# A change to a kernel

A Trainium2 kernel in raw Bass. Each change is traced through the code before it is run; then its result is given, and at the end why.

## The inputs

From the reference program:

~~~python
D_MODEL = 1024
BATCH = 1
SEQ = 256
DEPTH = 1
N_META = 16
POOL_WIDTH = D_MODEL // 2
POOL_WINDOWS = (2, 4, 8, 16)
POOL_GROUP = POOL_WIDTH // len(POOL_WINDOWS)
N_HEADS = 8
HEAD_DIM = 64
ATTN_WIDTH = N_HEADS * HEAD_DIM
Q_BLOCK = 128
RMS_EPS = 1e-6
IN_SIZES = (POOL_WIDTH, POOL_WIDTH, ATTN_WIDTH, ATTN_WIDTH, ATTN_WIDTH, ATTN_WIDTH, N_HEADS, D_MODEL, D_MODEL)
N_IN = 2 * POOL_WIDTH + 4 * ATTN_WIDTH + N_HEADS + 2 * D_MODEL
DEPTH_2 = 2
CHUNK = 64
EPS = 1e-6
N_A_LAYERS = DEPTH_2 // 2
N_B_LAYERS = DEPTH_2 - N_A_LAYERS
A_HEADS = 6
A_HEAD_DIM = 128
A_WIDTH = A_HEADS * A_HEAD_DIM
CONV_K = 4
B_HEADS = 6
QK_NOPE = 128
QK_ROPE = 64
V_HEAD = 128
Q_LORA = 256
KV_LORA = 256
B_WIDTH = B_HEADS * V_HEAD
ROPE_THETA = 10000.0
N_MEM = 256
MEM_HEADS = 4
MEM_HEAD_DIM = 64
MEM_WIDTH = MEM_HEADS * MEM_HEAD_DIM
D_FF = 2816
MIX_WIDTH = A_WIDTH + MEM_WIDTH
A_IN = 4 * A_WIDTH + 2 * A_HEADS + MEM_WIDTH
B_IN = Q_LORA + MEM_WIDTH
_drawn_inputs = setup_inputs
def setup_inputs(seed=0):
    out = dict(first_inputs(seed))
    for name, value in second_inputs(seed + 1).items():
        if name != "x":
            out[name + "_2"] = value
    return out
def setup_inputs(seed=0):
    import zlib
    import numpy as np
    out = dict(_drawn_inputs(seed))
    spreads = {}
    factors = {'norm_g': 4.756,
     'ffn1_norm_2': 4.481,
     'mix_norm_2': 3.507,
     'ffn2_norm_2': 5.605,
     'mem_norm_2': 8.0,
     'a_out_norm_2': 5.469,
     'b_q_norm_2': 8.0,
     'kv_in_norm_2': 8.0,
     'kv_lat_norm_2': 8.0,
     'final_norm_2': 2.814}
    for name, (base, spread) in spreads.items():
        noise = np.random.default_rng([zlib.crc32(name.encode()), seed]).standard_normal(out[name].shape)
        drawn = base * np.exp(spread * noise) if base else spread * noise
        out[name] = __import__('jax').numpy.asarray(drawn.astype(out[name].dtype))
    for name, factor in factors.items():
        out[name] = (out[name] * factor).astype(out[name].dtype)
    return out
~~~

## The kernel

This version passes the check below. Parts that the changes do not touch are left out, as marked.

~~~python
from contextlib import ExitStack
import numpy as np
import concourse.bass as bass
from concourse import mybir
F32 = mybir.dt.float32
F32R = mybir.dt.float32r
I32 = mybir.dt.int32
ALU = mybir.AluOpType
ACT = mybir.ActivationFunctionType
AX = mybir.AxisListType
P = 128
D = 1024
KC = D // P
SEQ = 256
# ... lines 15 to 19 left out
DH, DK = 6, 128
MEMH = 4
# ... lines 22 to 99 left out
STORES = (slice(0, 4), slice(4, 6), slice(6, 8))
FORGET, MEM_A, MEM_B, MLA, HEADS = 0, 8, 12, 16, 22
# ... lines 102 to 105 left out
SCALE = {"forget": HD1 ** -0.5, "mem_a": 64 ** -0.5, "mem_b": 64 ** -0.5, "mla": (128 + 64) ** -0.5}
def kind(a):
    return "forget" if a < MEM_A else "mem_a" if a < MEM_B else "mem_b" if a < MLA else "mla"
# ... lines 109 to 112 left out
def program(nc, dram, out):
    with ExitStack() as ctx:
        def place(name, at, shape, dtype=F32):
            return (nc.alloc_sbuf_tensor_at(name, list(shape), dtype, offset=at),
                    (at + int(np.prod(shape[1:])) * 4 + 31) // 32 * 32)
        x, at = place("x", (nc.sbuf_base + 31) // 32 * 32, [P, KC, SEQ])
        xg, at = place("xg", at, [P, 2, KC, TOK], F32R)
        xg_hi, xg_lo = xg[:, 0], xg[:, 1]
        at_raw = at
        raw, at = place("raw", at, [P, RAW, 2, UNIT])
        w_hi, at = place("w_hi", at, [P, RING, UNIT], F32R)
        w_lo, at = place("w_lo", at, [P, RING, UNIT], F32R)
        acc, at = place("acc", at, [P, TOK])
        sq, at = place("sq", at, [P, 2, TOK])
        root, at = place("root", at, [P, TOK])
        rstd, at = place("rstd", at, [P, TOK])
        rstd_mem, at = place("rstd_mem", at, [P, SEQ])
        par, at = place("par", at, [P, N_PARAM])
        const, at = place("const", at, [P, N_CONST])
        mem_k, at = place("mem_k", at, [P, 2, 2, SEQ])
        mem_v, at = place("mem_v", at, [P, 2, 2, SEQ])
        scaled, _ = place("scaled", at - 4 * 4 * 2 * SEQ, [P, KC, SEQ])
        cos, at = place("cos", at, [P, SEQ])
        sin, at = place("sin", at, [P, SEQ])
        small, at = place("small", at, [P, 96])
        free0 = at
        h_both, at = place("h_both", free0, [P, 2, FT, SEQ], F32R)
        h_hi, h_lo = h_both[:, 0], h_both[:, 1]
        mix_end = at
        spread_r, _ = place("spread_r", at, [P, 2, P])
        gate_n, at = place("gate_n", at, [P, 2, SEQ])
        gate_s, at = place("gate_s", at, [P, 2, SEQ])
        hid, at_kv = place("hid", at, [P, 2, SEQ])
        xk_hi, at = place("xk_hi", at_kv, [P, KC, SEQ], F32R)
        xk_lo, at = place("xk_lo", at, [P, KC, SEQ], F32R)
        assert at <= nc.sbuf_usable_end
        c_kv, at = place("c_kv", free0 + 10 * 4 * SEQ, [P, 2, SEQ])
        c_hi, at = place("c_hi", at, [P, 2, SEQ], F32R)
        c_lo, at = place("c_lo", at, [P, 2, SEQ], F32R)
        rot_k, at = place("rot_k", at, [P, 2, SEQ])
# ... lines 153 to 158 stand in the diff
        v1, at = place("v1", at, [P, 2, 4, 192])
        v_meta, at = place("v_meta", at, [P, 512])
        v_turn, at = place("v_turn", at, [P, 64])
        s_meta, at = place("s_meta", at, [P, 2, P])
        pt1, at = place("pt1", at, [P, 640])
        z_attn, at_z = place("z_attn", at, [P, 4, SEQ])
        turns4, _ = place("turns4", at, [P, 4, SEQ])
        z_pool, at_u = place("z_pool", at_z, [P, 4, SEQ])
        u1, at = place("u1", at_u, [P, 4, TOK])
        pooled, at_g = place("pooled", at, [P, 4, SEQ])
        gates, at_m = place("gates", at_g, [P, KC, 2, SEQ])
        mem_x, at_y = place("mem_x", at_m, [P, KC, SEQ])
        y1, at = place("y1", at_y, [P, 4, SEQ])
        assert at <= nc.sbuf_usable_end
        x0, at = place("x0", at_g, [P, KC, TOK])
        wf = par[:, 0:184]
        wf_hi, at = place("wf_hi", at, [P, 184], F32R)
        wf_lo, at = place("wf_lo", at, [P, 184], F32R)
        assert at <= at_m
        s1, at = place("s1", at_g, [P, 8, N_MASK1])
        pool_tmp, at = place("pool_tmp", at, [P, 2, TOK])
        assert at <= at_m
        sq_in, _ = place("sq_in", at_m, [P, KC, TOK])
        cb, at = place("cb", at_m, [P, 8, TOK])
        bias, at = place("bias", at, [P, 2, N_MASK1])
        assert at <= nc.sbuf_usable_end
        lf, at = place("lf", at_z, [8, SEQ + META])
        lf2, at = place("lf2", at, [8, SEQ + META])
        c8, at = place("c8", at, [8, TOK])
        assert at <= at_u
        pos, at = place("pos", at_u, [P, SEQ], I32)
        ang, at = place("ang", at, [P, SEQ])
        turn, at = place("turn", at, [P, SEQ])
        assert at <= at_u + 4 * 4 * TOK
        pool_hi, at = place("pool_hi", free0, [P, 4, SEQ], F32R)
        pool_lo, at = place("pool_lo", at, [P, 4, SEQ], F32R)
        assert at <= at_k1
        y_hi, at = place("y_hi", at_u, [P, 8, SEQ], F32R)
        assert at <= at_g
        y_lo, at = place("y_lo", at_k1, [P, 8, SEQ], F32R)
        mem_hi, at = place("mem_hi", at_g, [P, KC, SEQ], F32R)
        mem_lo, at = place("mem_lo", at, [P, KC, SEQ], F32R)
        gated, at = place("gated", at_z, [P, 2, 512])
        merged, at = place("merged", at_y, [P, 2, SEQ])
        kqv, at = place("kqv", free0, [P, 18, SEQ])
        gate_a, at = place("gate_a", at, [P, DH, SEQ])
        qm_a, at_w = place("qm_a", at, [P, 2, SEQ])
        cx, at = place("cx", at_w, [P, 2, SEQ + 4])
        cy, at = place("cy", at, [P, 2, SEQ])
        csq, at_b = place("csq", at, [P, 4, SEQ])
        inv_x, at = place("inv_x", at_w, [P, GROUPS, 3, P])
        inv_c, at = place("inv_c", at, [P, GROUPS, 3, P])
        rhs1, at_l = place("rhs1", at_w, [P, DH, P])
        vn1, at_l = place("vn1", at_l, [P, DH, P])
        assert max(at, at_l) <= at_b
        ba, at_c = place("ba", at_b, [38, SEQ])
        cols, at_s = place("cols", at_c, [P, 256])
        sp1, at = place("sp1", at_s, [38, SEQ])
        sp2, at = place("sp2", at, [38, SEQ])
        om_a, _ = place("om_a", at_s, [P, 2, SEQ])
        spread, at_d = place("spread", at, [P, DH, SEQ])
        p_a, at_p = place("p_a", at, [P, 2, 512])
        pt_a, at_p = place("pt_a", at_p, [P, 512])
        assert at_p <= at_d
        dec, at = place("dec", at_d, [P, DH, SEQ])
        at_n = at + DH * SEQ * 4
        inv_f, at = place("inv_f", at_d, [P, GROUPS, 3, P])
        inv_d, at = place("inv_d", at, [P, GROUPS, 3, P])
        d_t, at = place("d_t", at, [P, DH, 2, P])
        assert at <= at_n
        o_t, _ = place("o_t", at_d, [P, 2, DH, P])
        n_lo, at_a = place("n_lo", at_n, [P, DH, 2, P])
        state, at = place("state", at_n, [P, DH, P])
        vn0, at = place("vn0", at, [P, DH, P])
        a_t, at = place("a_t", at_a, [P, 2 * DH, P])
        assert at <= nc.sbuf_usable_end
        wba, at = place("wba", at_a, [P, 394])
        wba_hi, at = place("wba_hi", at, [P, 394], F32R)
        wba_lo, at = place("wba_lo", at, [P, 394], F32R)
        assert at <= nc.sbuf_usable_end
# ... lines 239 to 244 stand in the diff
        lat_hi, at = place("lat_hi", at, [P, 2, SEQ], F32R)
        lat_lo, at = place("lat_lo", at, [P, 2, SEQ], F32R)
        rot_s, at_s = place("rot_s", at, [P, 3, SEQ])
        qsq, _ = place("qsq", at, [P, 2, SEQ])
        cat_lo_b, at = place("cat_lo_b", at_s, [P, 8, SEQ], F32R)
        s_b, at = place("s_b", at, [P, 2, 512])
        pt_b, at = place("pt_b", at, [P, 512])
        qm_b, at = place("qm_b", at, [P, MEMH, SEQ])
        sq_b, _ = place("sq_b", at, [P, KC, SEQ])
        q_nope, at = place("q_nope", at, [P, 6, SEQ])
        q_rope, at = place("q_rope", at, [P, 3, SEQ])
        q_raw, _ = place("q_raw", at, [P, 3, SEQ])
        cat_hi_b, at = place("cat_hi_b", at, [P, 8, SEQ], F32R)
        assert at <= mix_end
        eps_c, one_c, half_c = small[:, 0:1], small[:, 1:2], small[:, 2:3]
        rc1, rcm = small[:, 4:7], small[:, 8:10]
        row_max, neg_max = small[:, 12:16], small[:, 16:20]
        row_sum, row_inv = small[:, 20:24], small[:, 24:28]
        q_var_c, q_scale, q_neg = small[:, 40:42], small[:, 42:44], small[:, 44:46]
        ba_col = cols[:, 0:76].rearrange("p (c r) -> p c r", c=2)
# ... lines 265 to 272 left out
        side = [ctx.enter_context(nc.psum_tensor(f"side{i}", [P, 512], F32)) for i in range(4)]
        def sem(name):
            return ctx.enter_context(nc.semaphore(name))
# ... lines 276 to 285 left out
        qsq_ready, q_summed, q_var, q_scaled, cleared, pair_done, raw_copied = (
            sem(n) for n in ("qsq_ready", "q_summed", "q_var", "q_scaled", "cleared", "pair_done", "raw_copied"))
# ... lines 288 to 296 left out
        probs_ready, pt_ready, pt_copied = sem("probs_ready"), sem("pt_ready"), sem("pt_copied")
        heads_done, o_copied = sem("heads_done"), sem("o_copied")
        q_cleared, v_cleared, c_out, c_in = sem("q_cleared"), sem("v_cleared"), sem("c_out"), sem("c_in")
        bias_ready, meta_done = sem("bias_ready"), sem("meta_done")
        v_out, v_in, v_meta_ready = sem("v_out"), sem("v_in"), sem("v_meta_ready")
        s_meta_ready = sem("s_meta_ready")
        pooled_ready, pool_hi_ready, pool_split = sem("pooled_ready"), sem("pool_hi_ready"), sem("pool_split")
        pool_taken = sem("pool_taken")
        act_z, y_done, y_hi_ready, y_split = sem("act_z"), sem("y_done"), sem("y_hi_ready"), sem("y_split")
        sum_done, merged_hi, merged_split = sem("sum_done"), sem("merged_hi"), sem("merged_split")
        x_new, half_added = sem("x_new"), sem("half_added")
        ang_ready, trig = sem("ang_ready"), sem("trig")
        silu_ready, hid_ready, h_hi_ready, h_ready = (
            sem("silu_ready"), sem("hid_ready"), sem("h_hi_ready"), sem("h_ready"))
        low_half, normed = sem("low_half"), sem("normed")
        conv0, conv_done, csilu, csq_ready, csum = (
            sem("conv0"), sem("conv_done"), sem("csilu"), sem("csq_ready"), sem("csum"))
        gate_silu, tap_done = sem("gate_silu"), sem("tap_done")
        ba_act, ba_dve, ba_t, col_act = (sem(n) for n in ("ba_act", "ba_dve", "ba_t", "col_act"))
        gram, decay_ready, n_ready, a_masked = (
            sem(n) for n in ("gram", "decay_ready", "n_ready", "a_masked"))
# ... lines 318 to 323 stand in the diff
        c_masked, x_ready, x_copied, joined, f_copied, first_ready, turned, second_ready = (
            sem(n) for n in ("c_masked", "x_ready", "x_copied", "joined", "f_copied", "first_ready", "turned",
                             "second_ready"))
        c_first, triangles_in, q_decayed = sem("c_first"), sem("triangles_in"), sem("q_decayed")
        rec_pe, rec_act, rec_dve = sem("rec_pe"), sem("rec_act"), sem("rec_dve")
        o_squared, o_summed, o_early, o_turned, o_gated = (
            sem(n) for n in ("o_squared", "o_summed", "o_early", "o_turned", "o_gated"))
        cat_hi_ready, cat_ready = sem("cat_hi_ready"), sem("cat_ready")
        lat_done, lat_hi_ready, lat_ready = sem("lat_done"), sem("lat_hi_ready"), sem("lat_ready")
        rope_ready = sem("rope_ready")
        scaled_ready, out_ready, stored = sem("scaled_ready"), sem("out_ready"), sem("stored")
        spread_ready, rows_ready = sem("spread_ready"), sem("rows_ready")
        ident = const[:, K_ID:K_ID + P]
        ones = const[:, K_ONE:K_ONE + P]
        rot = const[:, K_ROT:K_ROT + P]
        causal = const[:, K_CAUS:K_CAUS + P]
        def gain(name, m):
            return par[:, GAIN[name] + m:GAIN[name] + m + 1] if isinstance(m, int) else \
                par[:, bass.ds(m + GAIN[name], 1)]
        def piece(tensor, u, b, n=1):
            return tensor[:, u % RING, b * P:(b + n) * P]
        def score_parts(a):
            if kind(a) == "forget":
                return s1[:, a, :], (0, 144), (144, 272)
            if kind(a) == "mla":
                return s_b[:, a % 2, :], (0, 128), (128, 256)
            return (p_a if kind(a) == "mem_a" else s_b)[:, a % 2, :], (0, 256), (256, 256)
        def key_blocks(a):
            if kind(a) == "forget":
                return [(META, P, 0, side[1], 0, 0), (META + P, P, 1, side[1], 256, 256)]
            second = 1 if kind(a) == "mla" else 0
            return [(0, P, 0, side[1], 0, 0), (P, P, second, side[1], 256, 256)]
        def probs_t(a):
            return {"forget": pt1, "mem_a": pt_a}.get(kind(a), pt_b)
        def first_half(which):
            return 2 * FT * FFNS.index(which) - (2 * FFN_FIRST["b1"] if which == "b1" else 0) \
# ... lines 360 to 365 stand in the diff
            return side[g // 2][:, g % 2 * SEQ:(g % 2 + 1) * SEQ]
        def turned_bank(j):
            return (side[0], side[3], side[1])[j]
        def gram_bank(h):
            return (side[3], side[1], side[0])[h % 3]
        def packed(g):
            return main[3 - 3 * g]
        def product(g):
            return side[2 * g]
        def turn_bank(g):
            return side[3 - 2 * g]
        def by_three(bank):
            return bank[:, 0:3 * P].rearrange("p (h n) -> p h n", h=3)
        def heads_of(g):
            return slice(3 * g, 3 * g + 3)
        def triangle(level):
            return triangles[(level - 1) // 3][:, (level - 1) % 3, :].unsqueeze(1).to_broadcast([P, 3, P])
        def level_mask(level):
            mask = const[:, K_LEV + level * P:K_LEV + (level + 1) * P] if level < LEVELS - 1 else triangles[2][:, 1, :]
            return mask.unsqueeze(1).to_broadcast([P, 3, P])
        rec = (main[1], main[2], main[3], main[0])
# ... lines 387 to 395 left out
        def _(sp):
# ... lines 397 to 411 left out
            for j in range(2):
                half = slice(KC // 2 * j, KC // 2 * (j + 1))
# ... lines 414 to 432 left out
        def _(act):
# ... lines 434 to 438 left out
            def split_hi(u, off=0):
# ... lines 440 to 445 left out
                act.activation(w_hi[:, u % RING, 0:n], raw[:, s % RAW, u % 2, 0:n],
                               ACT.Copy).then_inc(hi_ready, 1)
# ... lines 448 to 455 left out
            def scale_hi(dst, src, g):
                act.activation(dst, src, ACT.Copy, scale=g).then_inc(xh_ready, 1)
            def root_of(name, n, width=D):
# ... lines 459 to 461 left out
                act.activation(root[:, 0:n], side[3][:, 0:n], ACT.Sqrt, bias=eps_c,
                               scale=1.0 / width).then_inc(root_ready, 1)
            def exps(a):
# ... lines 465 to 469 left out
                for t, (c, n) in enumerate(parts):
                    i = 2 * (a % 2) + t
                    act.activation(buf[:, c:c + n], src[:, c:c + n], ACT.Exp, bias=neg_max[:, i:i + 1],
                                   scale=q_scale[:, t:t + 1] if kind(a) == "mla" else SCALE[kind(a)], accum_out=row_sum[:, i:i + 1]).then_inc(exp_ready, 1)
            def copy_pt(a):
# ... lines 475 to 478 left out
                act.activation(probs_t(a)[:, 0:n], side[1][:, 0:n], ACT.Copy).then_inc(pt_copied, 1)
# ... lines 480 to 484 left out
            for k in range(KC):
                act.wait_ge(x0_in[k // (KC // 2)], 16)
                scale_hi(xg_hi[:, k, :], x0[:, k, :], gain("in1", k))
                if k == 0:
                    act.activation(wf_hi[:, :], wf, ACT.Copy).then_inc(small_hi, 1)
            act.wait_ge(first_in, 16)
            for i in range(2):
                half = slice(i * KC * P // 2, (i + 1) * KC * P // 2)
                act.activation(w_hi[:, 0, half], raw[:, 0, 0, half], ACT.Copy).then_inc((half_hi, hi_ready)[i], 1)
            for u in range(1, RING + 2):
                if u < 3:
                    rows = slice((u - 1) * KC // 2, u * KC // 2)
# ... lines 497 to 500 left out
            for u in range(40):
# ... lines 502 to 509 left out
                if u == POOL_AT:
                    act.wait_ge(pool_taken, 4)
                    act.activation(y_hi[:, 0:4, :], y1[:, :, :], ACT.Copy).then_inc(y_hi_ready, 1)
# ... lines 513 to 537 left out
                if u == 22:
                    act.wait_ge(pt_ready, 9)
                    act.activation(pt1[:, 384:640], side[1][:, 0:256], ACT.Copy).then_inc(pt_copied, 1)
                    act.wait_ge(scores_ready, 8)
                    act.dma_start(mem_x[:, :, :], dram["mem"]).then_inc(mem_in, 16)
                if u == 23:
                    act.wait_ge(pooled_ready, 4)
                    act.activation(pool_hi[:, :, :], pooled[:, :, :], ACT.Copy).then_inc(pool_hi_ready, 1)
# ... lines 546 to 551 left out
                if u == 27:
                    act.wait_ge(y_done, 1)
                    act.activation(y_hi[:, 4:8, :], y1[:, :, :], ACT.Copy).then_inc(y_hi_ready, 1)
# ... lines 555 to 565 left out
            for m in range(KC):
                act.wait_ge(sum_done, m + 1)
                act.activation(xg_hi[:, m, 0:SEQ], merged[:, m % 2, :], ACT.Copy).then_inc(merged_hi, 1)
# ... lines 569 to 583 left out
            def residual(m, t, c, name, i, per):
# ... lines 585 to 589 left out
                if name == "kv":
                    act.activation(xk_hi[:, row, :], x[:, row, :], ACT.Copy, scale=gain("kv", row))\
                       .then_inc(xk_half, 1)
                square(x[:, row, :], SEQ, c + m)
            def ffn(which):
# ... lines 595 to 602 left out
                def take_low(dst, n, i):
                    act.wait_ge(unit_used, u0 + n + 1 + i * 8)
                    act.activation(dst, main[(t0 + n) % 4][:, SEQ:2 * SEQ], ACT.Copy).then_inc(low_half, 1)
                def up(t, i=0):
# ... lines 607 to 623 left out
                    act.activation(h_hi[:, row, :], hid[:, t % 2, :], ACT.Copy).then_inc(h_hi_ready, 1)
# ... lines 625 to 641 left out
                else:
                    act.activation(root[:, 0:1], one_c, ACT.Sqrt, bias=eps_c)
                    for m in range(KC):
                        slot(u0 + 2 * m)
                        residual(m, FIRST_TILE["down_" + which], SQ0[then], then, 0, 0)
                        act.activation(scaled[:, m, :], x[:, m, :], ACT.Copy, scale=gain("end2", m)).then_inc(scaled_ready, 1)
# ... lines 648 to 657 left out
            act.activation(wba_hi[:, :], wba[:, :], ACT.Copy).then_inc(small_hi, 1)
            for t in range(26):
                if t < 25:
                    slot(u0 + t)
                if t < 18:
# ... lines 663 to 665 left out
                    act.activation(cy[:, t % 2, :], cx[:, t % 2, 3:3 + SEQ], ACT.Copy,
# ... lines 667 to 670 left out
                if 1 <= t <= 12:
                    act.wait_ge(csilu, t)
                    if t > 4:
                        act.wait_ge(csum, t - 4)
# ... lines 675 to 680 left out
                    act.activation(small[32:38, 30:31], par[32:38, C_ALOG:C_ALOG + 1], ACT.Exp).then_inc(ba_act, 1)
                    link(act.activation(sp2[32:38, :], sp2[32:38, :], ACT.Exp, scale=-1.0))
                    act.activation(sp2[32:38, :], sp2[32:38, :], ACT.Ln, bias=one_c[32:38, :]).then_inc(ba_act, 1)
                if t == 7:
                    act.wait_ge(ba_dve, 2)
                    act.dma_start(delta_rows, ba[32:38, :]).then_inc(rows_out, 16)
                if t == 8:
                    act.wait_ge(rows_out, 16)
                    act.dma_start(spread[:, :, :], delta_rows.rearrange("h n -> (h n)").partition_broadcast(P)
                                  .rearrange("p (h n) -> p h n", h=DH)).then_inc(spread_in, 16)
                if 11 <= t < 14:
                    if t == 11:
                        act.wait_ge(spread_in, 16)
                        act.wait_ge(col_copied, 3)
                    for h in (2 * t - 22, 2 * t - 21):
                        for c in range(2):
                            ins = act.activation(dec[:, h, c * P:(c + 1) * P], spread[:, h, c * P:(c + 1) * P],
                                                 ACT.Abs, bias=g_col[:, c, h:h + 1], scale=-1.0)
                    if t == 13:
                        link(ins)
                if t == 13:
# ... lines 702 to 707 stand in the diff
                    act.wait_ge(act_chain, local[0])
                    act.wait_ge(col_act, 1)
                    for i in range(3):
                        ins = act.activation(k_dec[j][:, i, :], side[1 + j][:, i * P:(i + 1) * P], ACT.Copy,
                                             scale=g_last[:, 3 * j + i:3 * j + i + 1])
                    ins.then_inc(kt_done, 1)
                if t == 18:
                    for g in range(GROUPS):
                        act.activation(dec[:, heads_of(g), :], dec[:, heads_of(g), :], ACT.Exp, scale=-1.0)\
                           .then_inc(decay_ready, 1)
                    act.activation(spread[:, :, P:SEQ], spread[:, :, P:SEQ], ACT.Exp).then_inc(late_ready, 1)
                if t in (20, 22, 24):
                    j = (t - 20) // 2
                    act.wait_ge(turned_v, j + 1)
                    act.wait_ge(kv_ready, 1)
                    for i in range(4):
                        h, c = 2 * j + i // 2, i % 2
                        ins = act.activation(kqv[:, 12 + h, c * P:(c + 1) * P], side[2][:, i * P:(i + 1) * P],
                                             ACT.Copy, scale=kv_scale[:, c, h:h + 1])
                    ins.then_inc(vt_done, 1)
            def copy_packed(g, level):
                act.wait_ge(first_ready, 2 * level - 1 + g)
                act.activation(inv_f[:, g, :, :], by_three(packed(g)), ACT.Copy).then_inc(f_copied, 1)
            for level in range(1, LEVELS):
                for g in range(GROUPS):
                    copy_packed(g, level)
                for g in range(GROUPS):
                    act.wait_ge(x_ready, 2 * level - 1 + g)
                    act.activation(inv_x[:, g, :, :], by_three(product(g)), ACT.Copy).then_inc(x_copied, 1)
# ... lines 737 to 739 left out
            def new_values(dst, j, seen):
                act.wait_ge(rec_pe, seen)
                act.activation(dst[:, 3 * j:3 * j + 3, :], rec[j][:, 0:3 * P], ACT.Copy).then_inc(rec_act, 1)
            def square_outputs(c, j):
                heads = slice(3 * j, 3 * j + 3)
# ... lines 745 to 769 left out
            def gate(j):
                pair = slice(2 * j, 2 * j + 2)
                act.activation(gate_a[:, pair, :], gate_a[:, pair, :], ACT.Silu).then_inc(gate_silu, 1)
            gate(0)
            act.wait_ge(o_copied, outputs_before(MEM_B))
            act.activation(cat_hi_a[:, 6:8, :], om_a[:, :, :], ACT.Copy).then_inc(cat_hi_ready, 1)
# ... lines 776 to 778 left out
            for j in range(3):
# ... lines 780 to 782 left out
                act.activation(cat_hi_a[:, 2 * j:2 * j + 2, :], gate_a[:, 2 * j:2 * j + 2, :], ACT.Copy)\
# ... lines 784 to 795 left out
            for t, tile in enumerate((FIRST_TILE["gu_b0"], FIRST_TILE["gu_b0_up"])):
# ... lines 797 to 803 left out
                act.activation(h_hi[:, t, :], hid[:, t, :], ACT.Copy).then_inc(h_hi_ready, 1)
                if t == 0:
                    act.wait_ge(lat_done, 2)
                    act.activation(c_hi[:, :, :], c_kv[:, :, :], ACT.Copy).then_inc(lat_hi_ready, 1)
            for j in range(2):
                slot(first_unit("w_knope") + j)
                if j == 0:
                    act.wait_ge(unit_used, first_unit("w_knope") + 1)
                    for h in range(3):
                        act.activation(k_nope[:, h, :], side[h][:, 0:SEQ], ACT.Copy).then_inc(k_taken, 1)
            for j in range(2):
                slot(first_unit("w_vmla") + j)
            act.activation(v_mla[:, 1, 0:512], side[0][:, :], ACT.Copy).then_inc(v_taken, 1)
            act.activation(v_mla[:, :, 512:768], side[1][:, :].rearrange("p (t n) -> p t n", t=2),
                           ACT.Copy).then_inc(v_taken, 1)
# ... lines 819 to 821 left out
            for j in range(2):
                slot(u0 + j)
                act.wait_ge(evac, FIRST_TILE["in_b"] + j + 1)
                act.activation(lat_hi[:, j, :], lat[:, j, :], ACT.Copy, scale=par[:, C_QLAT + j:C_QLAT + j + 1])\
# ... lines 826 to 829 left out
            def cat_hi(k, done):
                act.wait_ge(heads_done, done)
                act.activation(cat_hi_b[:, k, :], side[2][:, SEQ:2 * SEQ], ACT.Copy).then_inc(cat_hi_ready, 1)
# ... lines 833 to 835 left out
            for i in range(3):
                if i < 2:
                    act.wait_ge(unit_used, r0 + i + 1)
                act.activation(q_raw[:, i, :], main[(FIRST_TILE["qrope"] + i) % 4][:, 0:SEQ], ACT.Copy)\
                   .then_inc(raw_copied, 1)
            exps(MEM_B)
            slot(r0 + 1)
            exps(MEM_B + 1)
            copy_pt(MEM_B)
            slot(r0 + 2)
            exps(MEM_B + 2)
            copy_pt(MEM_B + 1)
            slot(r0 + 3)
            cat_hi(6, MEM_B + 2)
            exps(MEM_B + 3)
            copy_pt(MEM_B + 2)
            act.wait_ge(q_scaled, 1)
            exps(MLA)
            copy_pt(MEM_B + 3)
            exps(MLA + 1)
            cat_hi(7, MEM_B + 4)
# ... lines 857 to 885 left out
            act.activation(spread_r[:, 1, :], ident, ACT.Copy, scale=rstd[:, 1:2]).then_inc(spread_ready, 1)
        @block.vector
        def _(dve):
# ... lines 889 to 924 left out
            def row_maxima(a):
# ... lines 926 to 949 left out
                if kind(a) == "mla":
# ... lines 951 to 978 left out
            for i in range(2):
                half = slice(i * KC * P // 2, (i + 1) * KC * P // 2)
# ... lines 981 to 999 left out
            for u in range(40):
# ... lines 1001 to 1042 left out
                if u < 4:
# ... lines 1044 to 1046 left out
                    for i, rows in enumerate((slice(0, 64), slice(64, P))):
# ... lines 1048 to 1126 left out
            for j in range(KC):
                layer, part = j // 4, j % 4
# ... lines 1129 to 1134 left out
                if part < 2:
                    unit_done(first_unit("w_memkv") + j)
                    taken(mem_k[:, layer, part, :], t0 + j, rstd_mem[:, :]).then_inc(evac, 1)
                elif part == 3:
                    unit_done(first_unit("w_memkv") + j)
                    for i in range(2):
                        dve.tensor_scalar(mem_v[:, layer, i, :], main[(t0 + j - 1 + i) % 4][:, 0:SEQ],
# ... lines 1142 to 1280 left out
            for t in range(25):
# ... lines 1282 to 1292 left out
                else:
                    taken(qm_a[:, t - 18, :] if t < 20 else gate_a[:, t - 20, :], in_tile(t),
# ... lines 1295 to 1322 left out
                if t == 12:
                    dve.wait_ge(csum, 6)
# ... lines 1325 to 1329 left out
                if t == 16:
                    dve.wait_ge(csum, 12)
# ... lines 1332 to 1401 left out
            for j in range(2):
                heads = slice(3 * j, 3 * j + 3)
# ... lines 1404 to 1445 left out
            for t, tile in enumerate((FIRST_TILE["gu_b0"], FIRST_TILE["gu_b0_up"])):
# ... lines 1447 to 1463 left out
                if t == 0:
# ... lines 1465 to 1471 left out
                    for i, half in enumerate((slice(0, 64), slice(64, P))):
# ... lines 1473 to 1495 left out
            for j in range(2):
                unit_done(u0 + 2 + j)
                for i, half in enumerate((slice(0, 64), slice(64, P))):
# ... lines 1499 to 1503 left out
            dve.tensor_scalar(q_var_c, side[2][:, 0:2], 1.0 / (256 * SCALE["mla"] ** 2), EPS / SCALE["mla"] ** 2,
# ... lines 1505 to 1521 left out
            row_maxima(MEM_B)
            rotary(0)
            rotary(1)
            row_maxima(MEM_B + 1)
            normalise(MEM_B)
            split_lo(out0)
            queries(0)
            row_maxima(MEM_B + 2)
            normalise(MEM_B + 1)
# ... lines 1531 to 1536 left out
            normalise(MEM_B + 2)
# ... lines 1538 to 1540 left out
            row_maxima(MEM_B + 3)
            cat_lo(6, 5)
            normalise(MEM_B + 3)
# ... lines 1544 to 1605 left out
        def _(gp):
# ... lines 1607 to 1650 left out
            gp.wait_ge(mask_in, 16)
            gp.wait_ge(c_in, 16)
            for a in range(6):
                add_bias(a)
            gp.wait_ge(v_in, 16)
            gp.tensor_tensor(v_meta[:, :].rearrange("p (h n) -> p h n", h=8),
                             v_turn[:, :].unsqueeze(1).to_broadcast([P, 8, 64]),
                             const[:, K_BLK:K_BLK + 8].unsqueeze(2).to_broadcast([P, 8, 64]),
                             ALU.mult).then_inc(v_meta_ready, 1)
            pool(0)
            add_bias(6)
            pool(1)
            add_bias(7)
            pool(2)
            pool(3)
            gp.wait_ge(probs_ready, 16)
            for t in range(2):
                ins = gp.tensor_copy(s_meta[:, t, :].rearrange("p (h n) -> p h n", h=8),
                                     s1[:, :, 144 * t:144 * t + META])
            ins.then_inc(s_meta_ready, 1)
            gp.wait_ge(consts_set, 3)
# ... lines 1672 to 1677 stand in the diff
                                 causal.unsqueeze(1).to_broadcast([P, 2, P]), ALU.mult).then_inc(a_masked, 1)
            gp.wait_ge(late_ready, 1)
            gp.wait_ge(gram, DH)
            q_late = kqv[:, 6:12, P:SEQ]
            gp.tensor_tensor(q_late, q_late, spread[:, :, P:SEQ], ALU.mult).then_inc(q_decayed, 1)
            gp.wait_ge(triangles_in, 3 * 16)
            for level in range(1, LEVELS):
                for g in range(GROUPS):
                    if level == 1:
                        gp.wait_ge(second_ready, g + 1)
                        gp.wait_ge(joined, g + 1)
                    else:
                        gp.wait_ge(x_ready, 2 * (level - 1) - 1 + g)
                    gp.tensor_tensor(inv_c[:, g, :, :], n_lo[:, heads_of(g), 0, :], level_mask(level), ALU.mult)\
                      .then_inc(c_masked, 1)
            gp.wait_ge(o_summed, 1)
            gp.tensor_tensor(o_inv[:, 0, :], o_sum[:, 0, :], half[:, 0, :], ALU.pow).then_inc(o_rooted, 1)
            gp.wait_ge(o_rooted, 1)
            gp.tensor_tensor(o_t[:, 0], o_t[:, 0], o_inv[:, 0, :].unsqueeze(2).to_broadcast([P, DH, P]),
                             ALU.mult).then_inc(o_early, 1)
# ... lines 1698 to 1707 stand in the diff
        def _(pe):
            def bank_of(t, off=0):
                if t >= 4:
                    pe.wait_ge(evac, t - 3 + off)
                return main[t % 4]
            def triple(dst, a_hi, a_lo, b_hi, b_lo, first, last):
                pe.matmul(dst, a_hi, b_hi, start=first, stop=False)
                pe.matmul(dst, a_lo, b_hi, start=False, stop=False)
                return pe.matmul(dst, a_hi, b_lo, start=False, stop=last)
            def unit_begin(u, off=0):
                pe.wait_ge(lo_ready, u + 1 + off)
            def unit_end(ins):
                ins.then_inc(unit_used, 1)
            def project(u, dst, hi, lo, off=0, first=None, ready=xg_ready):
                unit_begin(u, off)
                for k in range(KC):
                    if first is not None:
                        pe.wait_ge(ready, first + k + 1)
                    ins = triple(dst, piece(w_hi, u, k), piece(w_lo, u, k), hi[:, k], lo[:, k], k == 0, k == KC - 1)
                unit_end(ins)
            xs_hi, xs_lo = xg_hi[:, :, 0:SEQ], xg_lo[:, :, 0:SEQ]
            def project_halves(u, bank, off=0, first=None):
                unit_begin(u, off)
                for k in range(KC):
                    if first is not None:
                        pe.wait_ge(xg_ready, first + k + 1)
                    pe.matmul(bank[:, :], piece(w_hi, u, k), xg[:, :, k, 0:SEQ], start=k == 0, stop=k == KC - 1,
                              skip_group_check=True)
                    ins = pe.matmul(bank[:, 0:SEQ], piece(w_lo, u, k), xs_hi[:, k], start=False, stop=k == KC - 1,
                                    skip_group_check=True)
                unit_end(ins)
            def norm_sum(name, n=SEQ):
                pe.wait_ge(acc_done, SQ0[name] + dict(NORMS)[name])
                if NORM[name] > 0:
                    pe.wait_ge(root_ready, NORM[name])
# ... lines 1743 to 1750 stand in the diff
                    pe.wait_ge(exp_ready, 2 * last + 2)
                elif last >= 0:
                    pe.wait_ge(rowmax_ready, last + 1)
                which, (_, *parts) = kind(a), score_parts(a)
                for t, (c, n) in enumerate(parts):
                    dst, q = score_bank(a)[:, c:c + n], slice(t * P, (t + 1) * P)
                    if which == "mla":
                        h = a - MLA
                        if t == 0:
                            pe.wait_ge(evac, FIRST_TILE[("qnope_first", "qnope_last")[h // 3]] + h % 3 + 1)
                        pe.matmul(dst, q_nope[:, h, q], k_nope[:, h, 0:n], start=True, stop=False)
                        ins = pe.matmul(dst, q_rope[:, h // 2, q], k_rope[:, h % 2, 0:n], start=False, stop=True)
                    elif which == "forget":
# ... lines 1764 to 1771 stand in the diff
                        ins = pe.matmul(dst, qm_b[:, h, q], mem_k[:, 1, h // 2, :], start=True, stop=True)
                ins.then_inc(scores_ready, 1)
            def turn_probs(a):
                pe.wait_ge(probs_ready, 2 * a + 2)
                if a > 0:
                    pe.wait_ge(pt_copied, copies_before(a))
                buf, *parts = score_parts(a)
                for key, keys, first, bank, col, _ in key_blocks(a):
                    for t in range(first, 2):
                        c = parts[t][0] + key
                        ins = pe.transpose(bank[0:keys, col + (t - first) * P:col + (t - first + 1) * P],
                                           buf[:, c:c + keys], ident)
                ins.then_inc(pt_ready, 1)
            def outputs(a):
                pe.wait_ge(pt_copied, copies_before(a + 1))
                which = kind(a)
                if which == "mem_a" and a % 2 == 0 and a > MEM_A:
                    pe.wait_ge(o_copied, outputs_before(a))
                if a == MEM_B:
                    pe.wait_ge(q_var, 1)
                if a == MEM_B + 2:
                    pe.wait_ge(cat_ready, 5)
# ... lines 1794 to 1810 stand in the diff
                pair, bank = a // 2, side[2 + a // 4]
                at_c = pair % 2 * SEQ
                for n, (_, _, first, _, _, col) in enumerate(key_blocks(a)):
                    ins = pe.matmul(bank[:, at_c + first * P:at_c + SEQ],
                                    v1[:, n, pair, 64 * (a % 2):64 * (a % 2) + P],
                                    pt1[:, col:col + (2 - first) * P],
                                    start=a % 4 == 0 and n == 0, stop=False, skip_group_check=True)
                ins.then_inc(heads_done, 1)
            def turn_meta():
                pe.wait_ge(pt_copied, 8)
                pe.wait_ge(s_meta_ready, 1)
                for t in range(2):
                    ins = pe.transpose(side[1][:, t * P:(t + 1) * P], s_meta[:, t, :], ident)
                ins.then_inc(pt_ready, 1)
            def meta_outputs():
                pe.wait_ge(pt_copied, 9)
                pe.wait_ge(v_meta_ready, 1)
                for pair in range(4):
                    ins = pe.matmul(side[2 + pair // 2][:, pair % 2 * SEQ:(pair % 2 + 1) * SEQ],
                                    v_meta[:, pair * P:(pair + 1) * P], pt1[:, 384:640],
                                    start=False, stop=True, skip_group_check=True)
# ... lines 1832 to 1834 left out
            for k in range(KC):
                pe.wait_ge(xg_ready, k + 1)
                w = slice(k * 8, k * 8 + P)
# ... lines 1838 to 1841 left out
            for u in range(40):
# ... lines 1843 to 1858 left out
                if 8 <= u < 12:
# ... lines 1860 to 1864 left out
                    for i, tok in enumerate((0, META, META + P)):
                        for kk in range(2):
                            k = 2 * j + kk
                            x_t = slice(tok, tok + P)
# ... lines 1869 to 1934 left out
            for layer in range(2):
                for j in range(2):
                    t = t0 + 4 * layer + j
                    project(u0 + 4 * layer + j, bank_of(t)[:, 0:SEQ], mem_hi, mem_lo, 0,
# ... lines 1939 to 1941 left out
                t = t0 + 4 * layer + 2
                banks = [bank_of(t + i) for i in range(2)]
                for j in range(2):
                    u = u0 + 4 * layer + 2 + j
                    unit_begin(u)
                    for i, bank in enumerate(banks):
                        for kk in range(4):
                            k, tok = 4 * j + kk, slice(i * P, (i + 1) * P)
# ... lines 1950 to 1952 left out
            def ffn(which):
# ... lines 1954 to 1967 left out
                with pe.Fori(0, 2) as i:
                    for m in range(4):
                        bank = bank_of(t0 + m, i * 4)
                        for j in range(2):
# ... lines 1972 to 1974 left out
                            for b in range(FT // 2):
                                k = j * (FT // 2) + b
                                pe.matmul(bank[:, :], piece(w_hi, u, b), h_both[:, :, k, :], start=k == 0,
                                          stop=k == FT - 1, skip_group_check=True)
                                ins = pe.matmul(bank[:, 0:SEQ], piece(w_lo, u, b), h_hi[:, k, :], start=False,
                                                stop=k == FT - 1, skip_group_check=True)
                            unit_end(ins)
            def mix_out(name, hi, lo, ready):
                order = sorted(range(KC), key=lambda k: ready[k])
# ... lines 1984 to 1994 left out
            chunks = (slice(0, P), slice(P, SEQ))
# ... lines 1996 to 1999 left out
            def three(dst, lhs, rhs, first=True):
                for i in range(3):
                    ins = pe.matmul(dst[:, i * P:(i + 1) * P], lhs(i), rhs(i), start=first, stop=True,
                                    skip_group_check=not first)
# ... lines 2004 to 2009 left out
            for t in range(24):
# ... lines 2011 to 2013 left out
                if t == 2:
                    bank = bank_of(BA_TILE)
                    pe.wait_ge(small_lo, 2)
                    for k in range(KC):
                        w = slice(k * 38, k * 38 + P)
# ... lines 2019 to 2021 left out
                if 4 <= t < 16:
# ... lines 2023 to 2030 left out
                    ins.then_inc(csum, 1)
# ... lines 2032 to 2220 left out
            for k in range(2):
                unit_begin(u0 + k)
                for dst, half, b, n in ((first_rows[:, :], 0, 0, 4), (side[0][:, :], 1, 0, 4),
                                        (side[1][:, 0:SEQ], 0, 4, 2), (side[1][:, SEQ:2 * SEQ], 1, 4, 2)):
                    tok = slice(half * P, (half + 1) * P)
# ... lines 2226 to 2228 left out
                    pe.matmul(dst, lhs_hi, v_hi, start=first, stop=False, skip_group_check=True)
                    pe.matmul(dst, lhs_lo, v_hi, start=False, stop=False, skip_group_check=True)
                    ins = pe.matmul(dst, lhs_hi, v_lo, start=False, stop=k == 1, skip_group_check=True)
# ... lines 2232 to 2259 left out
            def out_block(u, b, k, m):
                first, last = k == OUT_ROWS[0] and m % 2 == 0, k == OUT_LAST[-1]
                pe.matmul(out_tile[m], piece(w_hi, u, b), cat_hi_b[:, k, :], start=first, stop=False,
                          skip_group_check=True)
                pe.matmul(out_tile[m], piece(w_lo, u, b), cat_hi_b[:, k, :], start=False, stop=False,
                          skip_group_check=True)
                return pe.matmul(out_tile[m], piece(w_hi, u, b), cat_lo_b[:, k, :], start=False, stop=last,
                                 skip_group_check=True)
# ... lines 2268 to 2290 left out
            scores(MEM_B)
            rotary(1)
            scores(MEM_B + 1)
            queries(0)
            turn_probs(MEM_B)
            scores(MEM_B + 2)
            for i in range(3):
                rotate(FIRST_TILE["qrot"] + i, q_raw[:, i, :], FIRST_TILE["qrope"] + i + 1)
            outputs(MEM_B)
            turn_probs(MEM_B + 1)
            queries(1)
            scores(MEM_B + 3)
            outputs(MEM_B + 1)
            turn_probs(MEM_B + 2)
# ... lines 2305 to 2307 left out
            outputs(MEM_B + 2)
            turn_probs(MEM_B + 3)
            scores(MLA + 1)
            out_row(0, 1)
            outputs(MEM_B + 3)
# ... lines 2313 to 2333 left out
            for t in range(2):
                pe.matmul(side[3][:, t:t + 1], acc[:, t * P:(t + 1) * P], ones[:, 0:1], start=t == 0, stop=False,
                          skip_group_check=True)
            pe.wait_ge(sq_ready, c + 1)
            for t in range(2):
                ins = pe.matmul(side[3][:, t:t + 1], sq[:, c % 2, t * P:(t + 1) * P], ones[:, 0:1], start=False,
                                stop=True, skip_group_check=True)
# ... lines 2341 to 2404 left out
    for which, gu, down in (("a1", v["ffn1_w_gu_2"][0], v["ffn1_w_down_2"][0]),
                            ("a2", v["ffn2_w_gu_2"][0], v["ffn2_w_down_2"][0]),
                            ("b1", v["ffn1_w_gu_2"][1], v["ffn1_w_down_2"][1]),
                            ("b2", v["ffn2_w_gu_2"][1], v["ffn2_w_down_2"][1])):
# ... lines 2409 to 2454 left out
        first = (768, 0, 1536)[t // 6] + t % 6 * P
# ... lines 2456 to 2485 left out
~~~

## The check

Each version is built for the chip and then run in the instruction-level simulator with its race detector on. The run must end, and the outputs must be finite and agree with the reference within bounds. A version can fail by a data race, a semaphore race, a deadlock, NaN or inf, wrong values, a read of memory that it has not written, or a refusal by the build. The simulator fills memory that was never written with NaN and refuses most reads of bytes that still belong to an earlier tile.

## Change 1, to the kernel above

~~~diff
--- before.py
+++ after.py
@@ -153,6 +153,7 @@
         k_nope, at = place("k_nope", at_kv, [P, 6, SEQ])
         k_rope, at = place("k_rope", at, [P, 2, SEQ])
         v_mla, at = place("v_mla", at, [P, 2, 6 * P])
+        v_pad_b, at = place("v_pad_b", at, [P, 2, 2, 192])
         assert at <= nc.sbuf_usable_end
         qz, at_k1 = place("qz", free0, [P, 8, SEQ])
         k1, at = place("k1", at_k1, [P, 4, TOK])
@@ -239,6 +240,9 @@
         tails = [at_raw + (i * UNIT + KC * P) * 4 for i in range(2 * RAW)]
         k_dec = [place(f"k_dec{i}", tails[i], [P, 3, P])[0] for i in range(2)]
         triangles = [place(f"triangles{i}", tails[2 + i], [P, n, P])[0] for i, n in enumerate((3, 3, 2))]
+        v_pad_a = [place(f"v_pad_a{i}", tails[5 + i], [P, 2, 192])[0] for i in range(2)]
+        k_odd, at = place("k_odd", at_l, [P, 2, SEQ])
+        assert at <= at_b
         cat_hi_a, at = place("cat_hi_a", free0, [P, 8, SEQ], F32R)
         cat_lo_a, at = place("cat_lo_a", at, [P, 8, SEQ], F32R)
         lat, at = place("lat", free0, [P, 2, SEQ])
@@ -318,6 +322,7 @@
         rows_out, spread_in, last_ready, sums_ready, root_done, kv_ready, late_ready, vt_done, kt_done = (
             sem(n) for n in ("rows_out", "spread_in", "last_ready", "sums_ready", "root_done", "kv_ready",
                              "late_ready", "vt_done", "kt_done"))
+        v_padded, k_moved, k_padded = sem("v_padded"), sem("k_moved"), sem("k_padded")
         o_root_done, o_inv_ready = sem("o_root_done"), sem("o_inv_ready")
         o_reduced, o_rooted = sem("o_reduced"), sem("o_rooted")
         turned_v, turned_k = sem("turned_v"), sem("turned_k")
@@ -360,6 +365,8 @@
                 - (2 * FFN_FIRST["b1"] + 4 if which == "b2" else 0)
         def joined_halves(which, t, i=0):
             return which != "b2" or t >= 2 or not isinstance(i, int)
+        def heads_apart(v):
+            return v.rearrange("p (g i n) -> p g i n", i=2, n=64)
         def chunks_of(j):
             return [0, 1] if j == 0 else [j + 1] if j < KC - 1 else []
         def pool_tile(g):
@@ -702,6 +709,14 @@
                     act.wait_ge(last_ready, 1)
                     act.activation(e_g, g_col, ACT.Exp)
                     act.activation(g_last, g_last, ACT.Exp).then_inc(col_act, 1)
+                if t in (7, 8):
+                    for i in range(2):
+                        ins = act.activation(v_pad_a[t - 7][:, :, 128 * i:128 * i + 64],
+                                             heads_apart(mem_v[:, 0, t - 7, :])[:, :, i, :], ACT.Copy)
+                    ins.then_inc(v_padded, 1)
+                if t == 17:
+                    act.wait_ge(csum, 12)
+                    act.activation(k_odd[64:P, :, :], mem_k[64:P, 0, :, :], ACT.Copy).then_inc(k_moved, 1)
                 if t in (15, 16):
                     j = t - 15
                     act.wait_ge(turned_k, j + 1)
@@ -1672,6 +1687,13 @@
             half = half_c.to_broadcast([P, 12]).rearrange("p (c h) -> p c h", c=2)
             gp.wait_ge(sums_ready, 1)
             gp.tensor_tensor(k_root, sums[:, :, 0:6], half, ALU.pow).then_inc(root_done, 1)
+            for i in range(2):
+                gp.memset(v_pad_a[i][:, :, 64:P], 0.0).then_inc(k_padded, 1)
+            gp.wait_ge(csum, 12)
+            gp.memset(k_odd[0:64, :, :], 0.0).then_inc(k_padded, 1)
+            gp.wait_ge(k_moved, 1)
+            gp.wait_ge(k_padded, 3)
+            gp.memset(mem_k[64:P, 0, :, :], 0.0).then_inc(k_padded, 1)
             for h in range(DH):
                 gp.wait_ge(n_ready, h + 1)
                 gp.tensor_tensor(a_t[:, 2 * h:2 * h + 2, :], a_t[:, 2 * h:2 * h + 2, :],
@@ -1698,10 +1720,16 @@
             gp.wait_ge(evac, FIRST_TILE["krope"] + 1)
             gp.memset(k_rope[64:P, 0, :], 0.0).then_inc(cleared, 1)
             gp.memset(k_rope[0:64, 1, :], 0.0).then_inc(cleared, 1)
+            gp.memset(v_pad_b[:, :, :, 64:P], 0.0).then_inc(cleared, 1)
+            for i in range(2):
+                for c in range(2):
+                    ins = gp.tensor_copy(v_pad_b[:, c, :, 128 * i:128 * i + 64],
+                                         heads_apart(mem_v[:, 1, c, :])[:, :, i, :])
+            ins.then_inc(cleared, 1)
             gp.wait_ge(evac, FIRST_TILE["in_b"] + 1)
             gp.memset(qm_b[64:P, :, :].rearrange("p (g i) n -> p g i n", i=2)[:, :, 0, :], 0.0).then_inc(cleared, 1)
             gp.memset(qm_b[0:64, :, :].rearrange("p (g i) n -> p g i n", i=2)[:, :, 1, :], 0.0).then_inc(cleared, 1)
-            gp.wait_ge(cleared, 4)
+            gp.wait_ge(cleared, 6)
             gp.wait_ge(q_var, 1)
             gp.tensor_tensor(q_scale, q_var_c, half_c.to_broadcast([P, 2]), ALU.pow).then_inc(q_scaled, 1)
         @block.tensor
@@ -1743,8 +1771,11 @@
                 pe.matmul(side[3][:, 0:n], ones, acc[:, 0:n], start=True, stop=True).then_inc(ss_ready, 1)
             def scores(a):
                 last = a - 2 if a >= MEM_A else a - 1
+                if a == MEM_A:
+                    pe.wait_ge(k_padded, 4)
+                    pe.wait_ge(v_padded, 2)
                 if a == MEM_B:
-                    pe.wait_ge(cleared, 4)
+                    pe.wait_ge(cleared, 6)
                 if a == MEM_B + 1:
                     pe.wait_ge(root_ready, NORM["mix_b"] + 1)
                 if last >= 0 and kind(last).startswith("mem"):
@@ -1764,8 +1795,8 @@
                         ins = pe.matmul(dst, qz[:, a, q], k1[:, a // 2, 0:n], start=True, stop=True)
                     elif which == "mem_a":
                         h = a - MEM_A
-                        r = slice(64 * (h % 2), 64 * (h % 2) + 64)
-                        ins = pe.matmul(dst, qm_a[r, h // 2, q], mem_k[r, 0, h // 2, :], start=True, stop=True)
+                        k = k_odd[:, h // 2, :] if h % 2 else mem_k[:, 0, h // 2, :]
+                        ins = pe.matmul(dst, qm_a[:, h // 2, q], k, start=True, stop=True)
                     else:
                         h = a - MEM_B
                         pe.wait_ge(evac, FIRST_TILE["in_b"] + 3 + h // 2)
@@ -1794,17 +1825,18 @@
                 if which == "mla":
                     pe.wait_ge(cat_ready, 6 + a - MLA)
                 blocks = key_blocks(a)
-                width = P if which == "mla" else 64
-                r = 0 if which == "mla" else 64 * (a % 2)
+                first_head, last_head = which == "mla" or a % 2 == 0, which == "mla" or a % 2 == 1
                 for n, (key, keys, first, _, _, col) in enumerate(blocks):
                     if which == "mla":
                         v = v_mla[:, key // P, (a - MLA) * P:(a - MLA + 1) * P]
                     else:
-                        h, layer = (a - MEM_A, 0) if which == "mem_a" else (a - MEM_B, 1)
-                        v = mem_v[:, layer, key // P, h * 64:h * 64 + 64]
+                        h = (a - MEM_A) % MEMH
+                        v_pad = v_pad_a[key // P] if which == "mem_a" else v_pad_b[:, key // P]
+                        v = v_pad[:, h // 2, 64 * (h % 2):64 * (h % 2) + P]
                     q = (2 - first) * P
-                    ins = pe.matmul(side[2][r:r + width, SEQ + first * P:2 * SEQ], v, probs_t(a)[0:keys, col:col + q],
-                                    start=n == 0, stop=n == len(blocks) - 1)
+                    ins = pe.matmul(side[2][:, SEQ + first * P:2 * SEQ], v, probs_t(a)[0:keys, col:col + q],
+                                    start=n == 0 and first_head, stop=n == len(blocks) - 1 and last_head,
+                                    skip_group_check=True)
                 ins.then_inc(heads_done, 1)
             def forget_outputs(a):
                 pe.wait_ge(pt_copied, a + 1)
~~~

### Trace

1. Hunks in order.
- H1: new SBUF `v_pad_b` [P,2,2,192] after `v_mla`.
- H2: new `v_pad_a[0..1]` [P,2,192] at `tails[5]`, `tails[6]`; `k_odd` [P,2,SEQ] at `at_l`.
- H3: semaphores `v_padded`, `k_moved`, `k_padded`.
- H4: view `heads_apart`.
- H5: ScalarE copies `mem_v` layer 0 into `v_pad_a` (t = 7, 8) and `mem_k[64:P, 0]` into `k_odd` (t = 17).
- H6: GpSimd memsets of `v_pad_a`, `k_odd[0:64]`, `mem_k[64:P, 0]`.
- H7: GpSimd memset and four copies into `v_pad_b`; `cleared` goes from 4 to 6.
- H8: TensorE waits on `k_padded`, `v_padded`, `cleared`.
- H9: `mem_a` scores contract over 128 partitions.
- H10: `outputs` writes all partitions of `side[2][:, SEQ:2*SEQ]` with new start and stop flags.

2. Space. `v_pad_b` takes 2·2·192·4 = 3072 bytes. From `at_kv`: `k_nope` 6144, `k_rope` 2048, `v_mla` 6144, plus 3072, gives 17408, against 16384 for `xk_hi` and `xk_lo`. `y1` ends at free0 + 70144 with TOK = 272 (the width of the parts (0,144), (144,272) is 416; `key_blocks` gives META + 2P keys), and passes the same assert. `FT` is left out; with D_FF/128 = 22, `at_kv` = free0 + 45056 + 6144 = free0 + 51200, and `v_pad_b` ends at free0 + 68608. The sum for `y1`: `qz` 8192, `k1` 4352, `v1` 6144, `v_meta` 2048, `v_turn` 256, `s_meta` 1024, `pt1` 2560, `z_attn` 4096, `z_pool` 4096, `u1` 4352, `pooled` 4096, `gates` 16384, `mem_x` 8192, `y1` 4096 = 69888, correcting the figure above. 68608 < 69888, so the assert holds.

3. `k_odd` starts at `at_l` = at_w + 6144 and ends at at_w + 8192. `at_b` = at_w + 2080 + 2048 + 4096 = at_w + 8224, so it fits. `csq` spans at_w + 4128 to 8224, so `k_odd` overlays `csq` slots 1 (its last 32 bytes) to 3. `inv_x` and `inv_c` take GROUPS·1536 = 3072 each and end at at_w + 6144, just short of `k_odd`. Is `csq` dead when `k_odd` is written? Both writers carry `wait_ge(csum, 12)`, and TensorE increments `csum` for `4 <= t < 16`, twelve times. ScalarE squares run for `1 <= t <= 12` and precede the sums that read them. Closed by `csum` 12.

4. `tails[5]`, `tails[6]` need 2·RAW ≥ 7 and a tail of 1536 bytes; `k_dec` [P,3,P] is also 1536 bytes. `RAW` is left out. `triangles` already uses `tails[4]`, so 2·RAW ≥ 6; whether index 6 exists is not shown. The lines that load `raw` are left out too, so overlap of a wide unit with these tails cannot be traced.

5. `v_pad_a` writers. ScalarE at t = 7 writes `v_pad_a[0][:, :, 0:64]` and `[:, :, 128:192]`, at t = 8 the same of `v_pad_a[1]`; `v_padded` reaches 2. `heads_apart` makes [P,2,2,64] from 256 columns; index i gives [P,2,64], matching the destination. GpSimd zeroes columns 64:128, disjoint from both. Only the second activation of each pair increments; the Trainium skill (PSUM — Partial Sum Buffer) states that the ScalarE and GpSimd queues are strict FIFO, and no instruction here reads the other's output. `mem_v` was written by VectorE at the `w_memkv` tiles, long before, and ScalarE has since waited on VectorE results (the FFN waits). All 192 columns are written before `scores(MEM_A)` passes `k_padded` 4 and `v_padded` 2.

6. `k_padded`: two `v_pad_a` memsets give 2, the `k_odd` memset 3, the `mem_k` memset 4. The wait for 3 is on GpSimd and stands before the fourth increment, so only three increments can meet it. TensorE waits for the total, 4. The zeroing of `mem_k[64:P, 0]` follows `k_moved`, which marks the end of ScalarE's read. TensorE's read of `k_odd[64:P]` is ordered through `k_moved`, then memset 4.

7. Can the new waits form a cycle? GpSimd now needs `csum` 12 and `k_moved` before its `n_ready` loop. ScalarE at t = 17 needs `csum` 12, produced at TensorE t = 15; VectorE already waits for it at t = 16. ScalarE before t = 17 waits on `turned_k` and `col_act`; GpSimd's `root_done` is issued before the new block. `a_masked` is delayed until after ScalarE's t = 17; `decay_ready` comes at t = 18, later still. No printed line makes ScalarE's t ≤ 17 depend on `a_masked`.

8. Scores. h = 0: `qm_a[:, 0]` against `mem_k[:, 0, 0]` with partitions 64:128 zero, leaving head 0. h = 1: `k_odd[:, 0]`, partitions 0:64 zero, leaving head 1. h = 2, 3 use index 1. `qm_a` is written on all partitions by `taken(qm_a[:, t - 18, :]...)`, so the zero products are finite. `scaled` aliases `mem_k` and `mem_v` only in the final FFN.

9. `cleared`: two `k_rope` memsets give 2, the `v_pad_b` memset 3, the last copy 4, two `qm_b` memsets 6. Both printed waits ask for the total of 6. A wait for a partial value in left-out lines cannot be checked. Only the fourth copy increments. The Trainium skill (GPSIMD Engine Reference) says the queue does not order the Q7 cores against each other, but each core serves its own 16 partitions and takes instructions in turn; no copy reads a Pool-written byte, and the destinations are disjoint: (c, i) = (0,0), (1,0), (0,1), (1,1).

10. What lay under `v_pad_b`? Its first 2048 bytes, at_kv + 14336 to 16384, are `xk_lo` rows 6 and 7. The writes follow `gp.wait_ge(evac, FIRST_TILE["krope"] + 1)`. The `k_rope` memsets behind that wait hit at_kv + 6144 to 8192, `xk_hi` rows 6 and 7, so that wait must already mark the end of the projections from `xk`; `triple` reads hi and lo of a row together. The remaining 1024 bytes belonged to the earlier `a_t` region, finished in layer A. The projection lines themselves are left out.

11. Outputs, a = 8: start on n = 0 only; `v_pad[:, 0, 0:128]` is [head 0 | zeros], so partitions 64:128 receive 0. n = 1 accumulates. a = 9: h = 1, columns 64:192 are [zeros | head 1], no start, stop on n = 1. Per the PSUM page, a matmul without `first_mm` adds where the bits are set. Does a start clear bank `side[2]` between a = 8 and 9, or 12 and 13? Between `outputs(MEM_B)` and `outputs(MEM_B + 1)` stand `turn_probs` (`side[1]`), `queries(1)` and `scores(MEM_B + 3)`; the banks of the last two are left out. Between 14 and 15 stand `turn_probs` (`side[1]`), `scores(MLA + 1)` and `out_row(0, 1)`, the banks of the last two also unseen. The layer A interleaving uses `product(1)` = `side[2]`, but its order against `outputs` is left out. Readers take pairs: `cat_hi(6, MEM_B + 2)` reads after head 13, and even heads wait on `o_copied` or `cat_ready` 5. For a = 12, h = 4 % 4 = 0; a = 15 gives h = 3. MLA flags are unchanged.

12. No printed line yields a fault. The riskiest new access is the odd head's accumulation without start into `side[2]`; it rests on `start=n == 0 and first_head` writing all 128 partitions, and no printed start intervenes. Next are the `xk_lo` overlay, closed by the `krope` evac wait, and the unseen `RAW`. A pass is expected.

Verdict before the run: it passes the check (chance of passing: 66 in 100).

### Result

The version failed with a data race.

~~~text
RaceCondition: Serialization hazard (Pool instruction with Q7 core 0 writing SBUF partitions 64-79 then Pool instruction with Q7 core 4 writing SBUF partitions 64-79): the earlier instruction is Pool instruction #73 and engine Pool is only synchronized with Pool instructions through #72 when the current instruction issues; two Q7 cores both reading, or both writing, the same 16 SBUF partitions at the same time can corrupt data and hang the Pool engine (seen on trn2 hardware). Make the Pool engine wait for the earlier instruction's completion before it issues the current one.
Earlier instruction:
I-6589 :  PL Memset wait:S[k_padded]>=3 out=[dt.float32@mem_k_61_set+65536:[[1024, 64], [1, 512]]] mode=Const constant=0  update:S[k_padded]++1
Current instruction:
I-6591 :  PL TensorTensor wait:S[n_ready]>=1 out=[dt.float32@a_t_145_set:[[1536, 128], [1, 256]]] in=[dt.float32@a_t_145_set:[[1536, 128], [1, 256]], dt.float32@const_60_set+1952:[[2088, 128], [0, 2], [1, 128]]] op=AluOpType.mult  update:S[a_masked]++1
~~~

## Trying a fix

The message sets memset #73 on `mem_k[64:P, 0]` against the first `a_t` multiply. Q7 cores are counted from the operand's start partition: on the memset core 0 writes 64-79, on the 128-partition multiply core 4 does. `gp.wait_ge(k_padded, 3)` covers only instructions through #72, and `n_ready` says nothing about #73, which raises `k_padded` to 4. Change 1 put the memset there. Pool has to wait for 4 before the multiply. The change repeats the slip twice at `v_pad_b`: its full-width memset follows `k_rope[64:P]` with no wait on `cleared`, and `qm_b[64:P]` follows full-width copies the same way. The increments count 2 after `k_rope`, 3 after the memset, 4 after the last copy, so waits for 2 and 4 separate them.

~~~diff
--- before.py
+++ after.py
@@ -1695,4 +1695,5 @@
             gp.wait_ge(k_padded, 3)
             gp.memset(mem_k[64:P, 0, :, :], 0.0).then_inc(k_padded, 1)
+            gp.wait_ge(k_padded, 4)
             for h in range(DH):
                 gp.wait_ge(n_ready, h + 1)
@@ -1721,4 +1722,5 @@
             gp.memset(k_rope[64:P, 0, :], 0.0).then_inc(cleared, 1)
             gp.memset(k_rope[0:64, 1, :], 0.0).then_inc(cleared, 1)
+            gp.wait_ge(cleared, 2)
             gp.memset(v_pad_b[:, :, :, 64:P], 0.0).then_inc(cleared, 1)
             for i in range(2):
@@ -1728,4 +1730,5 @@
             ins.then_inc(cleared, 1)
             gp.wait_ge(evac, FIRST_TILE["in_b"] + 1)
+            gp.wait_ge(cleared, 4)
             gp.memset(qm_b[64:P, :, :].rearrange("p (g i) n -> p g i n", i=2)[:, :, 0, :], 0.0).then_inc(cleared, 1)
             gp.memset(qm_b[0:64, :, :].rearrange("p (g i) n -> p g i n", i=2)[:, :, 1, :], 0.0).then_inc(cleared, 1)
~~~

Each wait asks for increments that Pool has already issued, so none can form a cycle, and every later increment of the same semaphore is issued after the wait. The totals 4 and 6 stay. All three meetings of shifted and full-width core maps are closed. What remains is what the first fault may have hidden: reuse of the `raw` tails under `v_pad_a`, the bytes under `v_pad_b`, and unprinted starts into `side[2]` between paired heads. A pass is more likely than not. Chance of passing: 72 in 100.

The patched version passed the check.

The run confirms the patched version under the check, though it was not run on a chip. The patch cures the fault: each wait stands between a half-partition Pool instruction and a full-width one. The two `cleared` waits are not proven needed, since no run tested them apart from the `k_padded` wait. It gives up the overlap of neighbouring Pool instructions at three places and keeps all of change 1. No further printed place needs mending.

## Why change 1 failed

The rule that decides the case comes from the failing run's message: two different Q7 cores must not both write, or both read, the same 16 partitions at once, whatever buffers they address. The Trainium skill (GPSIMD Engine Reference) says that consecutive Pool instructions are no barrier between cores. In the passing kernel no half-partition memset stood between the `k_root` instruction and the `a_t` loop. The message reports corruption and Pool hangs seen on trn2.

The trace in hindsight. Step 6 checked who waits on `k_padded` ("TensorE waits for the total, 4") and never looked at the GpSimd instruction after the `mem_k[64:P, 0]` memset, which the diff's context prints. The wait on `cleared` that already stood after the `qm_b` memsets, ahead of the full-width `q_scale` instruction, was the pattern to compare.

Step 9 closed on "each core serves its own 16 partitions and takes instructions in turn", whose first half does not hold across instructions that start at different partitions. It therefore also passed over the `k_rope[64:P, 0, :]` and `qm_b[64:P]` memsets beside the full-width work on `v_pad_b`, where the patched version waits as well.

Step 7 treated the delay to `a_masked` only as a deadlock question. Step 11's "even heads wait on `o_copied` or `cat_ready` 5" is too wide: the printed lines of `outputs` give those waits to a = 10 and a = 14, while a = 12 waits on `q_var` and a = 8 on neither. That is not what failed. Step 12's "No printed line yields a fault" is false, since both instructions of the message are printed in the diff.

To carry over. When a change adds a GpSimd compute instruction, compare the start partitions of its operands with those of the GpSimd instructions before and after it. If two different cores would both read, or both write, the same 16 partitions, even in different buffers, the later instruction must not issue until the earlier one is known to be complete, for example by a wait on its completion count.
